# A change to a kernel

A Trainium2 kernel in raw Bass. Each change is traced through the code before it is run; then its result is given, and at the end why.

## The inputs

From the reference program:

~~~python
D_MODEL = 1024
BATCH = 1
SEQ = 1024
DEPTH = 2
A_HEADS = 8
A_HEAD_DIM = 64
A_WIDTH = A_HEADS * A_HEAD_DIM
DILATED_PATTERNS = ((128, 1), (512, 4), (2048, 16))
A_HALF_STEPS = 64
A_BLOCK = 64
REL_BUCKETS = 32
REL_MAX_DISTANCE = 1024
B_HEADS = 4
B_KEY_DIM = 128
B_VAL_DIM = 256
B_K_WIDTH = B_HEADS * B_KEY_DIM
B_V_WIDTH = B_HEADS * B_VAL_DIM
B_GATE_RANK = 16
B_GATE_NORMALIZER = 16.0
C_HEADS = 12
C_HEAD_DIM = 128
C_WIDTH = C_HEADS * C_HEAD_DIM
MIX_WIDTH = A_WIDTH + B_V_WIDTH
AB_IN_WIDTH = 3 * A_WIDTH + 2 * B_K_WIDTH + B_V_WIDTH + 2 * B_GATE_RANK + MIX_WIDTH
C_IN_WIDTH = 5 * C_WIDTH
CHUNK = 32
N_EVEN = (DEPTH + 1) // 2
N_ODD = DEPTH // 2
NORM_EPS = 1e-5
DEEPNORM_ALPHA = (2 * DEPTH) ** 0.25
DEEPNORM_BETA = (8 * DEPTH) ** -0.25
DEPTH_2 = 1
GRID_W = 64
CTX_LEN = 256
CHUNK_2 = 64
CONV_W = 5
POOL_WINDOWS = (2, 4, 8, 16)
POOL_DIM = D_MODEL // 4
POOL_GROUP = POOL_DIM // len(POOL_WINDOWS)
SSD_DIM = 3 * D_MODEL // 8
SSD_HEAD_DIM = 64
EPS = 1e-6
def setup_inputs(seed=0):
    out = dict(first_inputs(seed))
    for name, value in second_inputs(seed + 1).items():
        if name != "x":
            out[name + "_2"] = value
    return out
def setup_inputs(seed=0):
    import zlib
    import numpy as np
    out = dict(_drawn_inputs(seed))
    spreads = {}
    factors = {'gla_gate_up': 2.981,
     'gla_gate_bias': 6.769,
     'gla_norm': 8.0,
     'hgrn_lower_bounds': 8.0,
     'hgrn_norm': 8.0,
     'rel_bias': 8.0,
     'ctx_2': 5.227,
     'c_ctx_2': 7.363,
     'norm1_g_2': 3.071,
     'norm2_g_2': 5.32,
     'pool_scale_2': 6.87,
     'ssd_conv_b_2': 8.0,
     'ssd_d_2': 200.0,
     'ssd_norm_g_2': 5.53,
     'gdn_norm_g_2': 8.0}
    for name, (base, spread) in spreads.items():
        noise = np.random.default_rng([zlib.crc32(name.encode()), seed]).standard_normal(out[name].shape)
        drawn = base * np.exp(spread * noise) if base else spread * noise
        out[name] = __import__('jax').numpy.asarray(drawn.astype(out[name].dtype))
    for name, factor in factors.items():
        out[name] = (out[name] * factor).astype(out[name].dtype)
    return out
~~~

## The kernel

This version passes the check below. Parts that the changes do not touch are left out, as marked.

~~~python
from contextlib import ExitStack
import numpy as np
import concourse.bass as bass
from concourse import mybir
F32 = mybir.dt.float32
I32 = mybir.dt.int32
U32 = mybir.dt.uint32
ALU = mybir.AluOpType
ACT = mybir.ActivationFunctionType
AX_X = mybir.AxisListType.X
P = 128
D = 1024
KB = D // P
SEQ = 1024
BANK = 512
def wait(eng, sem, value):
    if not isinstance(value, int) or value > 0:
        eng.wait_ge(sem, value)
# ... lines 19 to 34 left out
def prologue(nc, tag, src, dst, rel_bias, buckets, vectors, vpad, c, c_ctx, sT, weights, ring, low_w, low_at):
    T = SEQ // P
    with ExitStack() as ctx:
        sb = lambda n, s, d=F32: ctx.enter_context(nc.sbuf_tensor(f"{tag}_{n}", s, d))
        sem = own_semaphores(nc, ctx, tag)
        raw = sb("raw", [P, T, D])
        ident = sb("ident", [P, P])
# ... lines 42 to 49 left out
        bias_loaded, zeroed, made, scaled, stored = sem("bias_loaded"), sem("zeroed"), sem("made"), sem("scaled"), sem("stored")
# ... lines 51 to 138 left out
    u, f, before = 0, 0, 0
# ... lines 140 to 154 left out
def project(nc, tag, jobs, loaded=None):
    W = max(j.width for j in jobs)
    with ExitStack() as ctx:
        sb = lambda n, s, d=F32: ctx.enter_context(nc.sbuf_tensor(f"{tag}_{n}", s, d))
        sem = own_semaphores(nc, ctx, tag)
# ... lines 160 to 238 left out
    def __init__(self, sb, sem, pbank, jobs, slots, ring, banks, stages, lead=0, ready=()):
# ... lines 240 to 361 left out
SNAP1, PLAIN, SNAP21, SNAP22, JOIN22, JOIN21, LAST = range(7)
# ... lines 363 to 373 left out
    def __init__(self, sem, xT, xs, ring, wsum, stage, ps, units, slots, held, lead=0):
# ... lines 375 to 431 left out
        sp.wait_ge(self.added if i in self.BY_DVE else self.moved, self.nth[f])
# ... lines 433 to 508 left out
def project_halves(nc, tag, xT, xs, ring, wsum, stage, units, ahead, low_w, low_out):
    HK = KB // 2
    with ExitStack() as ctx:
        sem = own_semaphores(nc, ctx, tag)
        low = ctx.enter_context(nc.sbuf_tensor(f"{tag}_low", [2 * RANK, 2, BANK], F32))
        ps = [ctx.enter_context(nc.psum_tensor(f"{tag}_ps{b}", [P, BANK], F32)) for b in range(6)]
        ps_l = [ctx.enter_context(nc.psum_tensor(f"{tag}_ps_l{b}", [P, BANK], F32)) for b in range(2)]
# ... lines 516 to 564 left out
CH = 32
NCH = SEQ // CH
FWD, BWD = 0, 1
TILES = SEQ // P
# ... lines 569 to 592 left out
    rows = w.rearrange("(k p) n -> p k n", p=P)
# ... lines 594 to 596 left out
def projected_scan(nc, tag, heads, xT, w, ring, bounds, out, gate_out, spill, q_scale):
# ... lines 598 to 601 left out
    C = heads * P
# ... lines 603 to 607 left out
    STEPS = heads * TILES
    SNAP1, PLAIN, SNAP21, SNAP22, JOIN22, JOIN21, LAST = range(7)
# ... lines 610 to 710 left out
    with ExitStack() as ctx:
        sb = lambda n, s, d=F32: ctx.enter_context(nc.sbuf_tensor(f"{tag}_{n}", s, d))
        sem = own_semaphores(nc, ctx, tag)
        pbank = lambda n: ctx.enter_context(nc.psum_tensor(f"{tag}_{n}", [P, BANK], F32))
# ... lines 715 to 737 left out
        ident = sb("ident", [P, P])
# ... lines 739 to 1189 left out
        def _(act):
            def take(f):
# ... lines 1192 to 1218 left out
                elif i == LAST:
                    act.wait_ge(added, added_at[f - LAST + JOIN21])
# ... lines 1221 to 1235 left out
            def move_keys(h, p):
                act.wait_ge(turned, carried(h, p) + 1)
                wait(act, upd_done, carried(h, max(0, p - 1)))
                act.activation(k_tok[:, p % 2, :, :], ps_a[(TILES * h + p) % 2][:, 0:2 * P].rearrange("p (d c) -> p d c", d=2), ACT.Copy).then_inc(ktok_done, 1)
            def move_out(g):
                act.wait_ge(out_done, g + 1)
                wait(act, stored[g % 2], 32 * (g // 2))
                act.activation(o_stage[:, g % 2, :, :], ps_a[g % 2][:, 2 * P:4 * P].rearrange("p (d c) -> p d c", d=2), ACT.Copy).then_inc(out_moved, 1)
# ... lines 1244 to 1281 left out
def close_layer(nc, tag, x, x_next, xT_next, o, gate, gain, w_out, ln_gain, ln_bias, V, alpha, ahead, attn=None, attn_heads=0):
# ... lines 1283 to 1285 left out
    W = A + WO
    NB = W // P
# ... lines 1288 to 1292 left out
    with ExitStack() as ctx:
        sb = lambda n, s, d=F32: ctx.enter_context(nc.sbuf_tensor(f"{tag}_{n}", s, d))
        sem = own_semaphores(nc, ctx, tag)
        pbank = lambda n: ctx.enter_context(nc.psum_tensor(f"{tag}_{n}", [P, BANK], F32))
# ... lines 1297 to 1299 left out
        ident = sb("ident", [P, P])
        of, ob = sb("of", [P, 2, WO]), sb("ob", [P, WO])
        gt = sb("gt", [P, 2, W])
        xt = sb("xt", [P, 2, D])
# ... lines 1304 to 1326 left out
        summed, squared, gated = sem("summed"), sem("squared"), sem("gated")
# ... lines 1328 to 1350 left out
        def _(sp):
# ... lines 1352 to 1360 left out
            def load_x(i, b):
                wait(sp, z_moved, 2 * i + (b - 1))
                sp.dma_start(xt[:, b, :], x[rows(i, b), :]).then_inc(x_loaded[b], 16)
# ... lines 1364 to 1389 left out
        def _(pool):
# ... lines 1391 to 1394 left out
            def front(i, b):
                n = 2 * i + b
                pool.wait_ge(loaded[b], 32 * i + 32)
                pool.tensor_tensor(of[:, b, :], of[:, b, :], ob[:, :], ALU.add).then_inc(summed, 1)
# ... lines 1399 to 1419 left out
        def _(act):
            act.wait_ge(consts, 1)
            def front(i, b):
# ... lines 1423 to 1428 left out
                act.wait_ge(summed, n + 1)
# ... lines 1430 to 1435 left out
            def move_y(i, b):
                n = 2 * i + b
                for g in range(NB // 4):
                    act.wait_ge(y_turned, 3 * n + g + 1)
                    wait(act, z_made, n)
                    act.activation(yT[:, 4 * g:4 * g + 4, :], ps_y[g][:, :].rearrange("p (j c) -> p j c", j=4), ACT.Copy).then_inc(y_moved, 1)
            def move_x(i, b):
                for h in range(2):
                    act.wait_ge(x_turned, 4 * i + 2 * b + h + 1)
                    act.activation(xT_next[:, 4 * h:4 * h + 4, rows(i, b)],
                                   ps_x[h][:, :].rearrange("p (j c) -> p j c", j=4), ACT.Copy).then_inc(x_moved, 1)
# ... lines 1447 to 1612 left out
def dilated_attention(nc, tag, qT, kT, vpad, vectors, attn, xT, xs, ring, wsum, bg_stage, units, sT, ada_w, ada):
# ... lines 1614 to 1620 left out
    with ExitStack() as ctx:
        sb = lambda n, s, d=F32: ctx.enter_context(nc.sbuf_tensor(f"{tag}_{n}", s, d))
        sem = own_semaphores(nc, ctx, tag)
        pbank = lambda n: ctx.enter_context(nc.psum_tensor(f"{tag}_{n}", [P, BANK], F32))
# ... lines 1625 to 1628 left out
        ident = sb("ident", [P, P])
        s_sb = sb("s_sb", [P, 2, 2, 256])
        pT = sb("pT", [P, 2, 2, 2, P])
        shift = sb("shift", [P, 2, 2])
# ... lines 1633 to 1645 left out
        weighted, summed, row_moved = (sem(n) for n in ("weighted", "summed", "row_moved"))
# ... lines 1647 to 1772 left out
        def _(pe):
# ... lines 1774 to 1804 left out
            def total(u):
# ... lines 1806 to 1808 left out
                pe.matmul(ps_a[0:1, 0:n * ADA_W], ones[:, :], acc[:, u % 2, 0:n, :], start=True, stop=True).then_inc(summed, 1)
# ... lines 1810 to 1825 left out
        def _(dve):
            def bias(g):
# ... lines 1828 to 1839 left out
                dve.tensor_scalar(shift[:, s % 2, :], stage[:, s, P:P + 2], -0.125, None, ALU.mult).then_inc(biased, 1)
            def weigh(u, kb, r):
                if kb == 0 and r == 0:
                    dve.wait_ge(ada_loaded[u % 2], 16 * (u // 2 + 1))
                    wait(dve, summed, u - 1)
# ... lines 1845 to 1872 left out
        def _(act):
# ... lines 1874 to 1881 left out
            def move(g):
# ... lines 1883 to 1886 left out
                act.activation(pT[:, s % 2, :, 0:n, :], ps_t[:, :].rearrange("p (h c q) -> p h c q", h=2, q=P)[:, :, 0:n, :], ACT.Copy).then_inc(p_moved, 1)
            def move_row(u):
                n = rows_of(u)
                act.wait_ge(summed, u + 1)
                wait(act, ada_stored, 16 * u)
                act.activation(row[:, 0:n, :], ps_a[0:1, 0:n * ADA_W].rearrange("p (r c) -> p r c", c=ADA_W), ACT.Copy).then_inc(row_moved, 1)
# ... lines 1893 to 1909 left out
def low_rank_scan(nc, tag, heads, V, qT, kT, vals, lowT, up, gate_bias, out, g_scale, q_scale, xT, jobs):
# ... lines 1911 to 1915 left out
    STEPS = heads * TILES
    LEAD = 4
    C = heads * P
    with ExitStack() as ctx:
        sb = lambda n, s, d=F32: ctx.enter_context(nc.sbuf_tensor(f"{tag}_{n}", s, d))
        sem = own_semaphores(nc, ctx, tag)
        pbank = lambda n: ctx.enter_context(nc.psum_tensor(f"{tag}_{n}", [P, BANK], F32))
        low, ups, shift = sb("low", [2 * CH, SEQ]), sb("ups", [2 * CH, C]), sb("shift", [P, 2, heads])
# ... lines 1924 to 1934 left out
        mask, ident, hold = sb("mask", [P, 2, P]), sb("ident", [P, P]), sb("hold", [1, 2])
# ... lines 1936 to 2218 left out
        def _(act):
            def gates(h, half):
# ... lines 2221 to 2223 left out
                for d in range(2):
                    act.activation(z[:, d, half * BANK:(half + 1) * BANK], ps_z[d][:, :], ACT.Identity, bias=shift[:, d, h:h + 1]).then_inc(z_moved, 1)
# ... lines 2226 to 2243 left out
            def move_keys(h, p):
                act.wait_ge(turned, carried(h, p) + 1)
                wait(act, upd_done, carried(h, max(0, p - 1)))
                act.activation(k_tok[:, p % 2, :, :], ps_k[:, 0:2 * P].rearrange("p (d c) -> p d c", d=2), ACT.Copy).then_inc(ktok_done, 1)
            def move_out(g):
                act.wait_ge(out_done, g + 1)
                wait(act, stored[g % 2], 32 * (g // 2))
                act.activation(o_stage[:, g % 2, :, :], ps_o[:, 0:2 * V].rearrange("p (d c) -> p d c", d=2), ACT.Copy).then_inc(out_moved, 1)
            for d in range(2):
                act.dma_start(ups[rank_rows(d), :], up[d]).then_inc(low_loaded, 16)
                with nc.allow_non_contiguous_dma(reason="a bias for each partition"):
                    act.dma_start(shift[:, d, :], gate_bias[d].rearrange("(c p) -> p c", p=P)).then_inc(low_loaded, 16)
# ... lines 2256 to 2287 left out
def close_and_modulate(nc, tag, x, x_next, hT, context, hcT, o, gate, gain, w_out, ln_gain, ln_bias, alpha, norm_g, ada, ada_bias):
    W = o[0].shape[1]
    H, NB = W // P, W // P
    CT = CTX // P
    LEFT = 640
    with ExitStack() as ctx:
        sb = lambda n, s, d=F32: ctx.enter_context(nc.sbuf_tensor(f"{tag}_{n}", s, d))
        sem = own_semaphores(nc, ctx, tag)
        pbank = lambda n: ctx.enter_context(nc.psum_tensor(f"{tag}_{n}", [P, BANK], F32))
# ... lines 2297 to 2300 left out
        ident = sb("ident", [P, P])
        of, ob, gt = (sb(n, [P, 2, W]) for n in ("of", "ob", "gt"))
        xt, y, yT = sb("xt", [P, 2, D]), sb("y", [P, W]), sb("yT", [P, NB, P])
        z, xn, squares = sb("z", [P, D]), sb("xn", [P, 2, D]), sb("squares", [P, D], mybir.dt.bfloat16)
        scaled, out = sb("scaled", [P, D]), sb("out", [P, D])
# ... lines 2306 to 2318 left out
        (summed, squared, gated, var_done, std_done, opened, y_done, y_turned, y_moved, z_made, z_moved,
         lvar_done, lstd_done, centred, x_done, m_std_done, scaled_done, h_done, h_turned, h_moved) = (sem(n) for n in names)
# ... lines 2321 to 2330 left out
        def _(sp):
# ... lines 2332 to 2337 left out
            def load_x(n):
                wait(sp, z_moved, 2 * (n - 1))
                sp.dma_start(xt[:, n % 2, :], x[n * P:(n + 1) * P, :]).then_inc(x_loaded[n % 2], 16)
# ... lines 2341 to 2351 left out
            scale, shift = slice(D, 2 * D), slice(0, D)
# ... lines 2353 to 2372 left out
        def _(pool):
# ... lines 2374 to 2378 left out
            def total(n):
                b = n % 2
                pool.wait_ge(loaded[b], 32 * (n // 2 + 1))
                pool.tensor_tensor(of[:, b, :], of[:, b, :], ob[:, b, :], ALU.add).then_inc(summed, 1)
# ... lines 2383 to 2399 left out
            def shifted(n):
                c = right if n == FINAL else slice(0, D)
                pool.wait_ge(scaled_done, place[False, n] + 1)
                if n:
                    pool.wait_ge(h_turned, 2 * place[False, n - 1] + 2)
                pool.tensor_tensor(out[:, c], scaled[:, c], m_shift[:, 0, c], ALU.add).then_inc(h_done, 1)
            def shifted_context(t):
                pool.wait_ge(scaled_done, place[True, t] + 1)
                pool.tensor_tensor(ctx_rows[t], scaled[:, :], m_shift[:, 1, :], ALU.add).then_inc(h_done, 1)
# ... lines 2409 to 2420 left out
        def _(act):
# ... lines 2422 to 2425 left out
            def head_norms(n):
                act.wait_ge(summed, n)
# ... lines 2428 to 2437 left out
            def move_y(n):
                for g in range(NB // 4):
                    act.wait_ge(y_turned, 3 * n + g + 1)
                    wait(act, z_made, 2 * n)
                    act.activation(yT[:, 4 * g:4 * g + 4, :], ps_y[g][:, :].rearrange("p (j c) -> p j c", j=4), ACT.Copy).then_inc(y_moved, 1)
# ... lines 2443 to 2448 left out
            def move_h(m):
                context_rows, t = order_h[m]
                dst = hcT if context_rows else hT
                for h in range(2):
                    act.wait_ge(h_turned, 2 * m + h + 1)
                    act.activation(dst[:, 4 * h:4 * h + 4, t * P:(t + 1) * P],
                                   ps_h[h][:, :].rearrange("p (j c) -> p j c", j=4), ACT.Copy).then_inc(h_moved, 1)
# ... lines 2456 to 2484 left out
        def _(pe):
# ... lines 2486 to 2494 left out
            def turn_h(m):
                context_rows, t = order_h[m]
                src = ctx_rows[t] if context_rows else out
                pe.wait_ge(h_done, m + 1)
                if (context_rows, t) == (False, FINAL):
                    pe.wait_ge(h_left, 1)
                for h in range(2):
                    wait(pe, h_moved, 2 * m + h - 1)
                    for j in range(4):
                        k = 4 * h + j
                        last = pe.transpose(ps_h[h][:, j * P:(j + 1) * P], src[:, k * P:(k + 1) * P], ident[:, :])
                    last.then_inc(h_turned, 1)
# ... lines 2507 to 2524 left out
        def _(dve):
# ... lines 2526 to 2561 left out
            def scale(m, rows, row):
                dve.wait_ge(m_std_done, m + 1)
                dve.reciprocal(mrstd[:, :], mstd[:, :])
                wait(dve, h_done, m)
# ... lines 2566 to 2591 left out
            def last_shift():
                dve.wait_ge(h_turned, 2 * place[False, FINAL - 1] + 2)
                dve.drain()
                dve.tensor_tensor(out[:, left], scaled[:, left], m_shift[:, 0, left], ALU.add).then_inc(h_left, 1)
# ... lines 2596 to 2619 left out
class Convolution:
    GROUPS = ((0, 4), (4, 8), (8, 10))
# ... lines 2622 to 2625 left out
        self.taps, self.shift = sb("taps", [P, TAPS, NT]), sb("shift", [P, NT])
        self.acc, self.out, self.stage = sb("acc", [P, 2, CONV_W]), sb("out", [P, 2, CONV_W]), sb("stage", [P, 2, T2, P])
        self.ident, self.makes = ident, makes
# ... lines 2629 to 2649 left out
    def load_taps(self, sp):
        with self.nc.allow_non_contiguous_dma(reason="taps and biases for each partition"):
            for j in range(TAPS):
                sp.dma_start(self.taps[:, j, :], self.w[j].rearrange("(n p) -> p n", p=P)).then_inc(self.w_loaded, 16)
            if self.bias is not None:
                sp.dma_start(self.shift[:, :], self.bias.rearrange("(n p) -> p n", p=P)).then_inc(self.w_loaded, 16)
# ... lines 2656 to 2659 left out
        rows = slice(n * P, (n + 1) * P)
# ... lines 2661 to 2687 left out
    def silu(self, act, n):
# ... lines 2689 to 2693 left out
        act.activation(self.out[:, n % 2, m], self.acc[:, n % 2, m], ACT.Silu,
                       bias=self.shift[:, n:n + 1] if self.bias is not None else 0.0).then_inc(self.out_done, 1)
    def move(self, act, n, g):
# ... lines 2697 to 2700 left out
        act.activation(self.stage[:, n % 2, a:b, :], self.bank(n, g)[:, 0:(b - a) * P].rearrange("p (t c) -> p t c", c=P),
                       ACT.Copy).then_inc(self.moved, 1)
# ... lines 2703 to 2725 left out
        self.raw, self.shift, self.rate = sb("dec_raw", [P, T2, N]), sb("dec_shift", [P, N]), sb("dec_rate", [P, N])
# ... lines 2727 to 2729 left out
        both, total = pbank("dec_ps_both"), pbank("dec_ps_total")
# ... lines 2731 to 2793 left out
def project_and_convolve(nc, tag, ident, mask, by_rows, by_columns, context, weights, at, conv_w, tok, first_jobs, jobs, ahead, *tables):
    PARTS = ((HALO, 0, BANK), (HALO + BANK, BANK, BANK), (CTX_AT, None, CTX))
    PER = 2
    with ExitStack() as ctx:
        sb = lambda n, s, d=F32: ctx.enter_context(nc.sbuf_tensor(f"{tag}_{n}", s, d))
        sem = own_semaphores(nc, ctx, tag)
        pbank = lambda n: ctx.enter_context(nc.psum_tensor(f"{tag}_{n}", [P, BANK], F32))
# ... lines 2801 to 2894 left out
        def _(act):
            def take(n, part):
# ... lines 2897 to 2900 left out
                act.activation(conv.u[:, n % 2, at_u:at_u + span], ps[(3 * n + part) % 2][:, 0:span], ACT.Copy).then_inc(u_moved, 1)
# ... lines 2902 to 2952 left out
STEPS = T2
# ... lines 2954 to 2966 left out
    rows = lambda a: a.rearrange("(t p) c -> p t c", p=P)
# ... lines 2968 to 2970 left out
def ssd_scan(nc, tag, mask, inputs, z, dt, cum, from_start, to_end, whole, logs, y_out):
# ... lines 2972 to 2975 left out
    with ExitStack() as ctx:
        sb = lambda n, s, d=F32: ctx.enter_context(nc.sbuf_tensor(f"{tag}_{n}", s, d))
        sem = own_semaphores(nc, ctx, tag)
        pbank = lambda n: ctx.enter_context(nc.psum_tensor(f"{tag}_{n}", [P, BANK], F32))
# ... lines 2980 to 2984 left out
        inter, both = sb("inter", [P, 2, SW]), sb("both", [P, 2, SW])
# ... lines 2986 to 3199 left out
def gdn_prepare(nc, tag, ident, mask, tok, beta, cum, logs, k_n, qT, kT, H, S, beta_rows, diag, attn_out, jobs, ready, ahead):
# ... lines 3201 to 3203 left out
    with ExitStack() as ctx:
        sb = lambda n, s, d=F32: ctx.enter_context(nc.sbuf_tensor(f"{tag}_{n}", s, d))
        sem = own_semaphores(nc, ctx, tag)
        pbank = lambda n: ctx.enter_context(nc.psum_tensor(f"{tag}_{n}", [P, BANK], F32))
        strict, rows = sb("strict", [P, SUB, SUB]), sb("rows", [P, 2, 2, SUB])
# ... lines 3209 to 3220 left out
        (loaded, consts, squared, std_done, normed, turned, t_moved, r_made, kk_made, kq_made,
         arg_done, kk_moved, exp_done, kq_done, h_done, beta_turned, beta_moved, beta_stored, diag_stored, rows_clear, rows_loaded) = (sem(n) for n in names)
# ... lines 3223 to 3229 left out
        def _(sp):
# ... lines 3231 to 3245 left out
            for k, t in enumerate(TILE_ORDER):
# ... lines 3247 to 3251 left out
                sp.wait_ge(h_done, k + 1)
# ... lines 3253 to 3271 left out
        def _(pool):
# ... lines 3273 to 3288 left out
            for k, t in enumerate(TILE_ORDER):
                pool.wait_ge(exp_done, k + 1)
                pool.wait_ge(kk_moved, 2 * k + 2)
                pool.tensor_tensor(H[:, t, :, :], kk[:, k % 2, :, :], dec[:, k % 2, :, :], ALU.mult).then_inc(h_done, 1)
# ... lines 3293 to 3347 left out
        def _(dve):
# ... lines 3349 to 3372 left out
            def args(k, d):
                t = TILE_ORDER[k]
                dve.wait_ge(r_made, 2 * k + 2 - d)
                if d == 1:
                    wait(dve, h_done, k - 1)
# ... lines 3378 to 3420 left out
        def _(act):
            act.wait_ge(beta_turned, 1)
            act.activation(beta_T[0:2 * T2 * GH, :], ps_t[0][0:2 * T2 * GH, 0:P], ACT.Copy).then_inc(beta_moved, 1)
# ... lines 3424 to 3430 left out
            for k, t in enumerate(TILE_ORDER):
                bg.move(act, LEAD + 3 * k)
                for m, dst in enumerate((qT, kT)):
                    act.wait_ge(turned, 2 * k + m + 1)
                    act.activation(dst[:, :, t * P:(t + 1) * P], ps_t[m][:, 0:PAIRS * P].rearrange("p (g i) -> p g i", g=PAIRS),
                                   ACT.Copy).then_inc(t_moved, 1)
                bg.move(act, LEAD + 3 * k + 1)
                act.wait_ge(kk_made, k + 1)
                wait(act, h_done, k - 1)
                for m in range(2):
                    out = kk[:, k % 2, :, :].rearrange("p (g m) i -> p m g i", m=2)[:, m]
                    act.activation(out, ps_t[m][:, 0:PAIRS * P].rearrange("p (g i) -> p g i", g=PAIRS), ACT.Copy).then_inc(kk_moved, 1)
# ... lines 3443 to 3454 left out
def gdn_base(nc, tag, ident, beta, S, diag, lower_rows, upper_rows, jobs, ready, levels):
    MIDDLE = 4
    PARTS = sum(j.units * j.fills for j in jobs)
    with ExitStack() as ctx:
        sb = lambda n, s, d=F32: ctx.enter_context(nc.sbuf_tensor(f"{tag}_{n}", s, d))
        sem = own_semaphores(nc, ctx, tag)
        pbank = lambda n: ctx.enter_context(nc.psum_tensor(f"{tag}_{n}", [P, BANK], F32))
# ... lines 3462 to 3467 left out
        R, L, E, F, M, nb32, nb64 = levels
# ... lines 3469 to 3549 left out
        def _(act):
            def turn(b):
                act.wait_ge(base_done, b + 1)
                act.activation(S_T[:, b, 0, :, :], S[:, b, 0, :, :].rearrange("p j i -> p i j"), ACT.Copy).then_inc(base_turned[0], 1)
# ... lines 3554 to 3558 left out
def gdn_levels(nc, tag, ident, H, lower_rows, upper_rows, inv_out, xbcT, conv_w, conv_b, xbc, bcT, levels):
    with ExitStack() as ctx:
        sb = lambda n, s, d=F32: ctx.enter_context(nc.sbuf_tensor(f"{tag}_{n}", s, d))
        sem = own_semaphores(nc, ctx, tag)
        pbank = lambda n: ctx.enter_context(nc.psum_tensor(f"{tag}_{n}", [P, BANK], F32))
        R, L, E, F, M, nb32, nb64 = levels
        F_T, X = (sb(n, [P, 2, GH, P]) for n in ("F_T", "X"))
        W = [sb(f"W{d}", [P, 2, GH, P]) for d in range(2)]
# ... lines 3567 to 3580 left out
        bank = lambda b, w=P: b[:, 0:3 * w].rearrange("p (h i) -> p h i", i=w)
# ... lines 3582 to 3632 left out
        def _(pe):
# ... lines 3634 to 3660 left out
            def x64(k):
                for h in range(GH):
                    if h % 3 == 0:
                        pe.wait_ge(m_done, 2 * k + 1 + h // 3 if k + 1 == T2 else 2 * k + 3 + h // 3)
                    last = pe.matmul(ps_a[h // 3][:, (h % 3) * P:(h % 3 + 1) * P], H[:, TILE_ORDER[k], h, :], E[:, k % 2, h, :], start=True, stop=True)
# ... lines 3666 to 3694 left out
        def _(act):
            def place(k):
# ... lines 3697 to 3699 left out
                for q, dst in ((0, F), (1, E), (2, E), (3, F)):
                    half = low if q < 2 else high
                    last = act.activation(dst[quarter(q), k % 2, :, half], ps_p[quarter(q), 0:2 * SUB * GH].rearrange("p (h i) -> p h i", i=2 * SUB), ACT.Copy)
                last.then_inc(p_moved, 1)
            place(0)
            for k in range(T2):
# ... lines 3706 to 3708 left out
                for g in range(2):
# ... lines 3710 to 3713 left out
                    act.activation(F_T[:, k % 2, three(g), :], bank(ps_f[g]), ACT.Copy).then_inc(f_moved, 1)
# ... lines 3715 to 3781 left out
def gdn_scan(nc, tag, inv, attn, tok, k_n, qT, kT, beta, from_start, to_end, whole, gate_ab, norm_g, y_out, next_loads):
    with ExitStack() as ctx:
        sb = lambda n, s, d=F32: ctx.enter_context(nc.sbuf_tensor(f"{tag}_{n}", s, d))
        sem = own_semaphores(nc, ctx, tag)
        pbank = lambda n: ctx.enter_context(nc.psum_tensor(f"{tag}_{n}", [P, BANK], F32))
# ... lines 3787 to 3792 left out
        inter, both = pair("inter", [P, 2, GW]), pair("both", [P, GW])
# ... lines 3794 to 3797 left out
        ps_k, ps_q, ps_n, ps_o = ([pbank(f"ps_{n}{d}") for d in range(2)] for n in "kqno")
# ... lines 3799 to 3801 left out
        kw_done, vb_done, k_made, q_made, resid_done, new_made, new_moved = (both_of(n) for n in
            ("kw_done", "vb_done", "k_made", "q_made", "resid_done", "new_made", "new_moved"))
# ... lines 3804 to 3811 left out
        LAST = STEPS - 1
# ... lines 3813 to 3845 left out
        def _(pool):
# ... lines 3847 to 3857 left out
            def ahead(s):
# ... lines 3859 to 3862 left out
                if s < LAST:
# ... lines 3864 to 3880 left out
            for s in range(STEPS):
                if 0 < s < LAST:
# ... lines 3883 to 3894 left out
            add(LAST)
        @block.tensor
        def _(pe):
            pe.wait_ge(cleared, 1)
            for s in range(STEPS):
# ... lines 3900 to 3905 left out
                if s >= FIRST:
                    for d in DIRS:
                        wait(pe, inter_done[d], s - FIRST)
                        for g in range(PAIRS):
                            last = pe.matmul(ps_q[d][:, g * P:(g + 1) * P], qT[:, g, cols[d]], state[d][:, g * P:(g + 1) * P], start=True, stop=True)
                        last.then_inc(q_made[d], 1)
# ... lines 3912 to 3918 left out
                if s < LAST:
# ... lines 3920 to 3935 left out
        def _(dve):
# ... lines 3937 to 3970 left out
            for s in range(STEPS):
# ... lines 3972 to 3980 left out
                if s >= FIRST:
                    for d in DIRS:
                        c = GC + d * GH
                        dve.wait_ge(q_made[d], s - FIRST + 1)
                        dve.tensor_tensor(by_head(inter[d][:, s % 2, :]), by_head(ps_q[d][:, 0:GW]), spread(from_start[:, order(s, d), c:c + GH], GH, GE), ALU.mult).then_inc(inter_done[d], 1)
# ... lines 3986 to 3988 left out
                if s < LAST:
# ... lines 3990 to 4002 left out
            output(LAST)
            scale(LAST - 1)
            squares(LAST)
            scale(LAST)
        @block.scalar
        def _(act):
# ... lines 4009 to 4014 left out
            for s in range(STEPS):
                for d in DIRS:
# ... lines 4017 to 4019 left out
                    act.activation(new[d][:, :], ps_n[d][:, 0:GW], ACT.Copy).then_inc(new_moved[d], 1)
# ... lines 4021 to 4025 left out
            roots(LAST)
EXPERTS = 16
# ... lines 4028 to 4030 left out
class PoolBranch:
# ... lines 4032 to 4065 left out
        ones, counts, inv, u, part, WIDE = self.ones, self.counts, self.inv, self.u, self.part, self.WIDE
# ... lines 4067 to 4118 left out
    def finish(self, act):
        act.wait_ge(self.loaded, 32)
        for g in range(4):
            for h in range(2):
                act.wait_ge(self.made, 2 * g + h + 1)
                act.activation(self.yT[self.part(g), g // 2, h * BANK:(h + 1) * BANK], self.ps[g % 2][h][self.part(g), :], ACT.Copy,
                               scale=self.scale[self.part(g), g // 2:g // 2 + 1]).then_inc(self.y_done, 1)
def mix_and_route(nc, tag, x, x_next, h, pool_uT, pool_w, pool_scale, spare, y_ssd, y_gdn, w_out, ada, ada_bias, norm_g, router_w, idx, gates, start_weights):
    POOLB = 2
    NY = KB - POOLB
    E = EXPERTS
# ... lines 4130 to 4135 stand in the diff
        pbank = lambda n: ctx.enter_context(nc.psum_tensor(f"{tag}_{n}", [P, BANK], F32))
        w = sb("w", [P, KB, D])
        pT = sb("pT", [P, POOLB, SEQ])
        gate, gain, shift = sb("gate", [P, D]), sb("gain", [P, D]), sb("shift", [P, D])
        y = sb("y", [P, 2, 2, SW])
        xt = sb("xt", [P, 2, D])
        yT = sb("yT", [P, 2, NY, P])
        part = sb("part", [P, 2, D])
        scaled, out = sb("scaled", [P, D]), sb("out", [P, 2, D])
# ... lines 4145 to 4164 stand in the diff
             "h_moved", "l_made", "shifted", "exp_done", "aff_done", "a_turned", "picked", "back"))
        block = ctx.enter_context(nc.Block())
        @block.sync
        def _(sp):
            def load(t):
                rows = slice(t * P, (t + 1) * P)
                wait(sp, summed, t - 1)
                wait(sp, turned, 2 * (t - 1))
                for src, dst in ((y_ssd, y[:, t % 2, 0, :]), (x, xt[:, t % 2, :])):
                    sp.dma_start(dst, src[rows, :]).then_inc(loaded[t % 2], 16)
                for r in range(P // GRID_W):
                    sp.dma_start(y[r * GRID_W:(r + 1) * GRID_W, t % 2, 1, :],
                                 y_gdn.rearrange("(w r) c -> r w c", r=GRID_H)[t * (P // GRID_W) + r]).then_inc(loaded[t % 2], 16)
            branch.load(sp)
            load(0)
            sp.dma_start(w[:, :, :], w_out.rearrange("(k p) n -> p k n", p=P)).then_inc(w_loaded, 16)
            for dst, src in ((gate[:, :], ada[0, GATE:GATE + D]), (out[:, 0, :], ada_bias[GATE:GATE + D])):
                sp.dma_start(dst, row_to_all(src, D)).then_inc(gate_loaded, 16)
# ... lines 4183 to 4189 stand in the diff
                sp.dma_start(x_next[rows, :], part[:, t % 2, :]).then_inc(x_stored[t % 2], 16)
                sp.wait_ge(h_done, t + 1)
                sp.dma_start(h[rows, :], out[:, t % 2, :]).then_inc(h_stored[t % 2], 16)
            load(1)
            for t in range(TILES):
                if t + 2 < TILES:
                    load(t + 2)
                else:
                    start_weights(sp, t + 2 - TILES)
                store(t)
            for b in range(2):
                sp.wait_ge(x_stored[b], 8 * TILES)
                sp.wait_ge(h_stored[b], 8 * TILES)
        @block.gpsimd
        def _(pool):
            make_identity(pool, ident)
# ... lines 4206 to 4211 stand in the diff
            def finish_h(t):
                pool.wait_ge(scaled_done, t + 1)
# ... lines 4214 to 4220 stand in the diff
        @block.tensor
        def _(pe):
            pe.wait_ge(consts, 1)
            def turn(t):
                pe.wait_ge(loaded[t % 2], 16 * (2 + P // GRID_W) * (t // 2 + 1))
                wait(pe, t_moved, 2 * t)
                for g in range(2):
# ... lines 4228 to 4237 left out
                last.then_inc(made, 1)
            def turn_h(t):
                pe.wait_ge(h_done, t + 1)
                wait(pe, h_moved, 2 * t)
                for g in range(2):
                    for j in range(4):
# ... lines 4244 to 4256 stand in the diff
            pe.wait_ge(w_loaded, 16)
            for t in range(TILES):
                mix(t)
                if t + 1 < TILES:
                    turn(t + 1)
# ... lines 4262 to 4271 stand in the diff
            last.then_inc(a_turned, 1)
            pe.wait_ge(picked, 1)
            pe.transpose(ps_h[0][:, 0:ROWS], where_f[:, :], ident[0:ROWS, 0:ROWS])
            pe.transpose(ps_h[0][:, ROWS:2 * ROWS], best_f[:, :], ident[0:ROWS, 0:ROWS]).then_inc(back, 1)
        @block.scalar
        def _(act):
            act.wait_ge(consts, 1)
            def move_y(t):
                for g in range(2):
                    act.wait_ge(turned, 2 * t + g + 1)
                    wait(act, made, t - 1)
                    act.activation(yT[:, t % 2, 3 * g:3 * g + 3, :], ps_t[g][:, 0:3 * P].rearrange("p (j c) -> p j c", j=3),
                                   ACT.Copy).then_inc(t_moved, 1)
            def norm(t):
                b = t % 2
                act.wait_ge(summed, t + 1)
                act.activation(junk[:, :], part[:, b, :], ACT.Square, accum_out=ss[:, b:b + 1])
                act.drain()
                act.activation(std[:, b:b + 1], ss[:, b:b + 1], ACT.Sqrt, scale=1.0 / D, bias=eps[:, 0:1]).then_inc(std_done, 1)
# ... lines 4291 to 4300 stand in the diff
                if t + 1 < TILES:
# ... lines 4302 to 4309 stand in the diff
        def _(dve):
            branch.average(dve)
            dve.wait_ge(gate_loaded, 32)
            dve.tensor_tensor(gate[:, :], gate[:, :], out[:, 0, :], ALU.add)
            dve.drain()
            def modulation():
                added = [hT[:, b, :, :].rearrange("p k c -> p (k c)") for b in range(2)]
                dve.wait_ge(vecs_loaded, 80)
                dve.scalar_tensor_tensor(out=scaled[:, :], in0=scaled[:, :], scalar=1.0, in1=added[0], op0=ALU.add, op1=ALU.add)
                dve.tensor_tensor(shift[:, :], shift[:, :], added[1], ALU.add).then_inc(vecs_done, 1)
                dve.drain()
                dve.tensor_tensor(gain[:, :], gain[:, :], scaled[:, :], ALU.mult)
                dve.drain()
            def gate_part(t):
                dve.wait_ge(made, t + 1)
                wait(dve, x_stored[t % 2], 16 * (t // 2))
                wait(dve, scaled_done, t - 1)
                for g in range(2):
# ... lines 4328 to 4333 stand in the diff
                dve.reciprocal(rstd[:, b:b + 1], std[:, b:b + 1])
                dve.drain()
# ... lines 4336 to 4341 stand in the diff
                    modulation()
                scale(t)
            dve.wait_ge(l_made, TILES)
            logits = ps_l[:, 0:TILES * E].rearrange("p (t e) -> p t e", e=E)
            along = lambda t: t[:, :].rearrange("p (t e) -> p t e", e=1).to_broadcast([P, TILES, E])
            dve.tensor_reduce(top[:, :], logits, AX_X, ALU.max)
            dve.drain()
            dve.tensor_tensor(aff[:, :, :], logits, along(top), ALU.subtract).then_inc(shifted, 1)
# ... lines 4350 to 4355 left out
            over = top[:, :].rearrange("p (c t e) -> p c t e", c=2, e=1).to_broadcast([P, 2, TILES // 2, E])
            for c in range(2):
                last = dve.tensor_tensor(halves[:, :, c * SECOND:c * SECOND + E], by_half(aff[:, :, :])[:, c], over[:, c], ALU.mult)
            last.then_inc(aff_done, 1)
            dve.wait_ge(a_turned, 1)
            dve.tensor_copy(affT[:, :], ps_z[0][0:ROWS, :])
            for r in range(CAP // 8):
                c = slice(8 * r, 8 * r + 8)
                dve.drain()
                dve.max(best[:, c], affT[:, :])
                dve.drain()
                dve.max_index(where[:, c], best[:, c], affT[:, :])
                if r < CAP // 8 - 1:
                    dve.drain()
                    dve.match_replace(affT[:, :], best[:, c], affT[:, :], NINF)
            dve.drain()
            for turned_list, found in ((best_f, best), (where_f, where)):
                dve.tensor_copy(turned_list[0:SECOND, :], found[0:SECOND, :])
                last = dve.tensor_copy(turned_list[SECOND:ROWS, :], found[SECOND:ROWS, ::-1])
            last.then_inc(picked, 1)
            dve.wait_ge(back, 1)
            dve.tensor_copy(lists[:, :, :], ps_h[0][:, 0:2 * ROWS].rearrange("p (n e) -> p n e", n=2))
            dve.drain()
            (at_a, at_b), (best_a, best_b) = ((lists[:, n, 0:E], lists[:, n, SECOND:ROWS]) for n in range(2))
# ... lines 4380 to 4392 left out
    sb = lambda n, s: ctx.enter_context(nc.sbuf_tensor(f"{tag}_{n}", s, F32))
    sem = own_semaphores(nc, ctx, tag)
    wg, wu, wd = sb("wg", [P, 2, KB, FF]), sb("wu", [P, 2, KB, FF]), sb("wd", [P, 2, FF // P, D])
    return (wg, wu, wd, [sem("gu_loaded0"), sem("gu_loaded1")], [sem("d_loaded0"), sem("d_loaded1")])
def experts_and_norm(nc, tag, h, idx, gates, weights, w_gate, w_up, w_down, total, ada, ada_bias, gate_at, gain, out):
    FB = FF // P
    with ExitStack() as ctx:
        sb = lambda n, s, d=F32: ctx.enter_context(nc.sbuf_tensor(f"{tag}_{n}", s, d))
        sem = own_semaphores(nc, ctx, tag)
        pbank = lambda n: ctx.enter_context(nc.psum_tensor(f"{tag}_{n}", [P, BANK], F32))
        ident = sb("ident", [P, P])
# ... lines 4404 to 4420 left out
        names = ("consts", "ready", "vecs_loaded", "idx_set", "turned", "t_moved", "g_made", "u_made", "g_act", "hid_done", "h_turned",
                 "h_moved", "d_made", "y_done", "added", "std_done", "normed")
        (consts, ready, vecs_loaded, idx_set, turned, t_moved, g_made, u_made, g_act, hid_done, h_turned, h_moved,
# ... lines 4424 to 4475 left out
        def _(dve):
# ... lines 4477 to 4483 left out
            def one(i, b, more):
# ... lines 4485 to 4492 left out
                dve.wait_ge(h_turned, n)
# ... lines 4494 to 4516 left out
        def _(act):
            def move_x(n, b):
                for g in range(2):
                    act.wait_ge(turned, 2 * n + g + 1)
                    act.activation(xT[:, b, 4 * g:4 * g + 4, :], ps_t[g][:, :].rearrange("p (j c) -> p j c", j=4), ACT.Copy).then_inc(t_moved, 1)
            def one(i, b, more):
# ... lines 4523 to 4528 left out
                act.wait_ge(h_turned, n + 1)
                act.wait_ge(d_made, n)
                act.activation(hidT[:, :, :], ps_h[:, :].rearrange("p (j c) -> p j c", j=FB), ACT.Copy).then_inc(h_moved, 1)
# ... lines 4532 to 4544 left out
        def _(pe):
# ... lines 4546 to 4554 left out
            def one(i, b, more):
# ... lines 4556 to 4572 left out
                last.then_inc(h_turned, 1)
# ... lines 4574 to 4591 left out
def network(nc, x, w_in_ab, gla_gate_up, gla_gate_bias, gla_norm, w_out_ab, w_in_c, hgrn_bounds, hgrn_norm, w_out_c,
# ... lines 4593 to 4597 left out
    A, B, C = 512, 1024, 1536
# ... lines 4599 to 4602 left out
    with nc.sbuf_tensor("xT", [P, KB, SEQ], F32) as xT:
# ... lines 4604 to 4607 left out
        with nc.sbuf_tensor("sT", [P, KB, 2], F32) as sT:
# ... lines 4609 to 4614 left out
            with ExitStack() as shared:
# ... lines 4616 to 4618 left out
                with nc.sbuf_tensor("l0_low_w", [P, KB, 2 * RANK], F32) as low_w:
# ... lines 4620 to 4625 left out
        with nc.sbuf_tensor("hgrn_ring", [P, 3, KB, 2 * P], F32) as ring:
# ... lines 4627 to 4648 left out
    with ExitStack() as outer, ExitStack() as right:
# ... lines 4650 to 4653 left out
        ident = outer.enter_context(nc.sbuf_tensor("ident", [P, P], F32))
        mask = outer.enter_context(nc.sbuf_tensor("mask", [P, 2, P], F32))
        with nc.sbuf_tensor("hT", [P, KB, SEQ], F32) as hT:
            with nc.sbuf_tensor("hcT", [P, KB, CTX], F32) as hcT:
                close_and_modulate(nc, "end1", x1, x2, hT, ctx_2[0], hcT, hgrn_o, gate_l1, hgrn_norm[0], w_out_c[0], ln_gain[1], ln_bias[1], alpha,
                                   norm1_g_2[0], ada, ada_b_2[0])
                first_w = right.enter_context(nc.sbuf_tensor("gdnp_first_w", [P, KB, P], F32, side="right"))
                with nc.sbuf_tensor("hT_cols", [P, KB, SEQ], F32) as hT_cols:
                    project_and_convolve(nc, "in2", ident, mask, hT, hT_cols, hcT, w, qkv_at, gdn_conv_w_2[0], qkv, [
# ... lines 4663 to 4668 left out
            with ExitStack() as ctx:
# ... lines 4670 to 4672 left out
                with nc.sbuf_tensor("gdn_H", [P, T2, GH, P], F32) as H, ExitStack() as upper:
                    with nc.sbuf_tensor("gdn_S", [P, 2, 2, SUB, SUB], F32) as S, nc.sbuf_tensor("gdnb_first_w", [P, KB, P], F32) as pool_first:
                        gdn_prepare(nc, "gdnp", ident, mask, qkv, beta, cum, logs, k_n, qT, kT, H, S, beta_rows, diag, attn_out, [
                            Job(CHANNEL, hT, SEQ, w, xbc_at, 128, 7, xbcT[:, lat]),
# ... lines 4677 to 4679 left out
                        levels = [level(n, 2, GH, P) for n in ("R", "L", "E", "F")] + [level("M", 2, GH, 2 * SUB)] + [level(n, T2, GH) for n in ("nb32", "nb64")]
                        gdn_base(nc, "gdnb", ident, beta, S, diag, lower_rows, upper_rows, [
                            Job(CHANNEL, hT, SEQ, w, 0, 128, 2, poolT),
                            Job(TOKEN, hT, SEQ, w, 2 * P, 192, 2, z),
                        ], [pool_first], levels)
                    gdn_levels(nc, "gdnl", ident, H, lower_rows, upper_rows, inv_out, xbcT, ssd_conv_w_2[0], ssd_conv_b_2[0], xbc, bcT, levels)
                inputs, loads = ssd_inputs(hT, sb("ssd_bc_T", [P, 4, ROWS2]), xbc, bcT, ssd_d_2[0], ssd_norm_g_2[0])
# ... lines 4687 to 4720 left out
~~~

## The check

Each version is built for the chip and then run in the instruction-level simulator with its race detector on. The run must end, and the outputs must be finite and agree with the reference within bounds. A version can fail by a data race, a semaphore race, a deadlock, NaN or inf, wrong values, a read of memory that it has not written, or a refusal by the build. The simulator fills memory that was never written with NaN and refuses most reads of bytes that still belong to an earlier tile. The race detector takes semaphore waits and drains, with what follows from them, as order. Queue order serves between TensorE's matmuls and transposes, except in the row-tile case below; on another engine it does not order a compute instruction's write after an earlier compute instruction's read, whatever the distance. It also counts as data races, when nothing orders them, two engines on one PSUM bank and 32-partition quadrant, reads included; two matmuls from different row tiles of one tiling mode into one bank and quadrant; and two Pool instructions in which different Q7 cores both read or both write the same 16 partitions, the cores being counted from each operand's start partition. A wait on an engine's compute instruction covers its earlier compute instructions. Most reads of SBUF or PSUM bytes last written under another tensor's name are refused, padding included.

## Change 1, to the kernel above

~~~diff
--- before.py
+++ after.py
@@ -4130,6 +4130,9 @@
     SECOND = 32
     ROWS = SECOND + E
     GATE, SHIFT, SCALE = 2 * D, 3 * D, 4 * D
+    GROUP = 32
+    GROUPS = P // GROUP
+    LAST = TILES - 1
     with ExitStack() as ctx:
         sb = lambda n, s, d=F32: ctx.enter_context(nc.sbuf_tensor(f"{tag}_{n}", s, d))
         sem = own_semaphores(nc, ctx, tag)
@@ -4145,20 +4148,22 @@
         junk = sb("junk", [P, D], mybir.dt.bfloat16)
         ss, std, rstd, eps = (sb(n, [P, 2]) for n in ("ss", "std", "rstd", "eps"))
         hT = sb("hT", [P, 2, KB, P])
-        rw, ident = sb("rw", [P, KB, E]), sb("ident", [P, P])
+        rw, ident = sb("rw", [P, KB, GROUP]), sb("ident", [P, P])
+        sel, quarters = sb("sel", [P, E]), sb("quarters", [P, P])
         aff = sb("aff", [P, TILES, E])
         halves = sb("halves", [P, TILES // 2, SECOND + E])
         top, total = sb("top", [P, TILES]), sb("total", [P, TILES])
-        affT = sb("affT", [ROWS, SEQ // 2])
+        affT = xt[0:ROWS, 0, 0:SEQ // 2]
         best, where = sb("best", [ROWS, CAP]), sb("where", [ROWS, CAP], U32)
         best_f, where_f = sb("best_f", [ROWS, CAP]), sb("where_f", [ROWS, CAP])
         lists, ahead, apart = sb("lists", [P, 2, ROWS]), sb("ahead", [P, E]), sb("apart", [P, E])
         ps_t, ps_z, ps_h = ([pbank(f"ps_{n}{g}") for g in range(2)] for n in "tzh")
-        ps_l = pbank("ps_l")
+        ps_l, ps_q = pbank("ps_l"), pbank("ps_q")
         branch = PoolBranch(nc, sb, sem, pool_uT, pool_w, pool_scale, spare, (ps_z, ps_h), pT)
         w_loaded, gate_loaded, vecs_loaded, rw_loaded, consts = (sem(n) for n in ("w_loaded", "gate_loaded", "vecs_loaded", "rw_loaded", "consts"))
         loaded = [sem("loaded0"), sem("loaded1")]
         x_stored, h_stored = [sem("x_stored0"), sem("x_stored1")], [sem("h_stored0"), sem("h_stored1")]
+        q_made, q_moved, rw_clear = (sem(n) for n in ("q_made", "q_moved", "rw_clear"))
         (vecs_done, turned, t_moved, made, gated, summed, std_done, scaled_done, h_done, h_turned, h_moved, l_made,
          shifted, exp_done, aff_done, a_turned, picked, back) = (sem(n) for n in (
              "vecs_done", "turned", "t_moved", "made", "gated", "summed", "std_done", "scaled_done", "h_done", "h_turned",
@@ -4183,7 +4188,8 @@
             for dst, src in ((scaled[:, :], ada[0, SCALE:SCALE + D]), (hT[:, 0, :, :].rearrange("p k c -> p (k c)"), ada_bias[SCALE:SCALE + D]), (gain[:, :], norm_g),
                              (shift[:, :], ada[0, SHIFT:SHIFT + D]), (hT[:, 1, :, :].rearrange("p k c -> p (k c)"), ada_bias[SHIFT:SHIFT + D])):
                 sp.dma_start(dst, row_to_all(src, D)).then_inc(vecs_loaded, 16)
-            sp.dma_start(rw[:, :, :], router_w.rearrange("(k p) e -> p k e", p=P)).then_inc(rw_loaded, 16)
+            sp.wait_ge(rw_clear, 1)
+            sp.dma_start(rw[:, :, 0:E], router_w.rearrange("(k p) e -> p k e", p=P)).then_inc(rw_loaded, 16)
             def store(t):
                 rows = slice(t * P, (t + 1) * P)
                 sp.wait_ge(summed, t + 1)
@@ -4206,6 +4212,13 @@
             pool.memset(eps[:, :], EPS2)
             pool.drain()
             branch.pad(pool)
+            pool.memset(rw[:, :, :], 0.0).then_inc(rw_clear, 1)
+            pool.memset(sel[:, :], 0.0)
+            pool.drain()
+            for n in range(GROUPS):
+                rows = slice(GROUP * n, GROUP * n + E)
+                pool.tensor_copy(sel[rows, :], ident[rows, rows])
+                pool.drain()
             pool.memset(halves[:, :, :], 0.0)
             pool.drain()
             pool.memset(ident[0:1, 0:1], 1.0).then_inc(consts, 1)
@@ -4214,7 +4227,7 @@
                 wait(pool, h_turned, 2 * (t - 1))
                 wait(pool, h_stored[t % 2], 16 * (t // 2))
                 pool.tensor_tensor(out[:, t % 2, :], scaled[:, :], shift[:, :], ALU.add).then_inc(h_done, 1)
-            for t in range(TILES):
+            for t in range(LAST):
                 pool.wait_ge(gated, t + 1)
                 pool.tensor_tensor(part[:, t % 2, :], part[:, t % 2, :], xt[:, t % 2, :], ALU.add).then_inc(summed, 1)
                 finish_h(t)
@@ -4244,13 +4257,19 @@
                         k = 4 * g + j
                         last = pe.transpose(ps_h[g][:, j * P:(j + 1) * P], out[:, t % 2, k * P:(k + 1) * P], ident[:, :])
                     last.then_inc(h_turned, 1)
-            def logits(t):
+            def by_group(t):
                 pe.wait_ge(h_moved, 2 * t + 2)
                 if t == 0:
                     pe.wait_ge(rw_loaded, 16)
+                wait(pe, q_moved, t)
                 for k in range(KB):
-                    last = pe.matmul(ps_l[:, t * E:(t + 1) * E], hT[:, t % 2, k, :], rw[:, k, :], start=(k == 0), stop=(k == KB - 1))
-                last.then_inc(l_made, 1)
+                    rows = slice(GROUP * (k % GROUPS), GROUP * (k % GROUPS + 1))
+                    last = pe.matmul(ps_q[rows, t % 2 * P:(t % 2 + 1) * P], rw[:, k, :], hT[:, t % 2, k, :],
+                                     start=(k < GROUPS), stop=(k >= KB - GROUPS), skip_group_check=True)
+                last.then_inc(q_made, 1)
+            def logits(t):
+                pe.wait_ge(q_moved, t + 1)
+                pe.matmul(ps_l[:, t * E:(t + 1) * E], quarters[:, :], sel[:, :], start=True, stop=True).then_inc(l_made, 1)
             turn(0)
             branch.project(pe)
             pe.wait_ge(branch.y_done, 8)
@@ -4262,10 +4281,15 @@
                 if t:
                     turn_h(t - 1)
                 if t > 1:
-                    logits(t - 2)
-            logits(TILES - 2)
-            turn_h(TILES - 1)
-            logits(TILES - 1)
+                    by_group(t - 2)
+                if t > 2:
+                    logits(t - 3)
+            by_group(LAST - 1)
+            logits(LAST - 2)
+            turn_h(LAST)
+            logits(LAST - 1)
+            by_group(LAST)
+            logits(LAST)
             pe.wait_ge(aff_done, 1)
             for t in range(TILES // 2):
                 last = pe.transpose(ps_z[0][0:ROWS, t * P:(t + 1) * P], halves[:, t, :], ident[:, :])
@@ -4291,10 +4315,14 @@
             def move_h(t):
                 for g in range(2):
                     act.wait_ge(h_turned, 2 * t + g + 1)
-                    wait(act, l_made, t - 1)
+                    wait(act, q_made, t - 1)
                     if t == 0:
                         act.wait_ge(vecs_done, 1)
                     act.activation(hT[:, t % 2, 4 * g:4 * g + 4, :], ps_h[g][:, :].rearrange("p (j c) -> p j c", j=4), ACT.Copy).then_inc(h_moved, 1)
+            def move_groups(t):
+                act.wait_ge(q_made, t + 1)
+                wait(act, l_made, t)
+                act.activation(quarters[:, :], ps_q[:, t % 2 * P:(t % 2 + 1) * P], ACT.Copy).then_inc(q_moved, 1)
             move_y(0)
             branch.finish(act)
             for t in range(TILES):
@@ -4302,8 +4330,13 @@
                     move_y(t + 1)
                 if t:
                     move_h(t - 1)
+                if t > 1:
+                    move_groups(t - 2)
+                if t == LAST:
+                    move_groups(LAST - 1)
                 norm(t)
-            move_h(TILES - 1)
+            move_h(LAST)
+            move_groups(LAST)
             act.wait_ge(shifted, 1)
             act.activation(aff[:, :, :], aff[:, :, :], ACT.Exp).then_inc(exp_done, 1)
         @block.vector
@@ -4328,6 +4361,9 @@
                     c = slice(g * BANK, (g + 1) * BANK)
                     last = dve.tensor_tensor(part[:, t % 2, c], ps_z[g][:, :], gate[:, c], ALU.mult)
                 last.then_inc(gated, 1)
+                if t == LAST:
+                    dve.drain()
+                    dve.tensor_tensor(part[:, t % 2, :], part[:, t % 2, :], xt[:, t % 2, :], ALU.add).then_inc(summed, 1)
             def scale(t):
                 b = t % 2
                 dve.wait_ge(std_done, t + 1)
@@ -4336,6 +4372,11 @@
                 wait(dve, h_done, t)
                 dve.scalar_tensor_tensor(out=scaled[:, :], in0=part[:, b, :], scalar=rstd[:, b:b + 1], in1=gain[:, :],
                                          op0=ALU.mult, op1=ALU.mult).then_inc(scaled_done, 1)
+                if t == LAST:
+                    wait(dve, h_turned, 2 * (t - 1))
+                    wait(dve, h_stored[b], 16 * (t // 2))
+                    dve.drain()
+                    dve.tensor_tensor(out[:, b, :], scaled[:, :], shift[:, :], ALU.add).then_inc(h_done, 1)
             for t in range(TILES):
                 gate_part(t)
                 if t == 0:
~~~

### Trace

**1. The hunks.** `TILES` = 8 and `E` = 16.
- Constants: `GROUP` = 32, `GROUPS` = 4, `LAST` = 7.
- Buffers: `rw` widens to [128, 8, 32]. `sel` [128, 16] and `quarters` [128, 128] are new. `affT` becomes the view `xt[0:48, 0, 0:512]`.
- New bank `ps_q`; new semaphores `q_made`, `q_moved`, `rw_clear`.
- SP: the `rw` load waits for `rw_clear` and fills columns 0:16.
- Pool: clears `rw` and builds `sel`; its tile loop stops at t = 6.
- PE: `by_group` writes `ps_q`, `logits` becomes one matmul, and the order changes.
- ACT: `move_h` waits on `q_made`; `move_groups` is new.
- DVE: takes tile 7's two adds, incrementing `summed` and `h_done`.

**2. Space.** PSUM holds `ps_t`, `ps_z`, `ps_h` (6 banks), `ps_l` and `ps_q`: 8 of 8. The branch is handed `(ps_z, ps_h)` and no `pbank`. SBUF per partition changes by +512 + 64 + 512 − 2048 bytes, a decrease.

**3. Are `rw` and `sel` written before use?**
- `pool.memset(rw[:, :, :], 0.0).then_inc(rw_clear, 1)` precedes the DMA through `sp.wait_ge(rw_clear, 1)`. PE waits `rw_loaded` 16 at t = 0, which covers both writes.
- `sel` is cleared and drained. Then rows 0:16, 32:48, 64:80 and 96:112 each receive a 16×16 identity block from `ident[rows, rows]`.
- The cores are counted from each start partition, so these copies touch partitions that other cores wrote. A `pool.drain()` stands before the first copy and after each one.
- `make_identity` lies before the drain that follows the `eps` memset. The later `memset(ident[0:1, 0:1], 1.0)` follows further drains and raises `consts`, which PE awaits first.
- The body of `branch.pad` is left out.

**4. Is `by_group` legal, and does it accumulate correctly?** `lhsT` is [128, 32], `rhs` is [128, 128], and the output is 32 partitions × 128 fp32 columns, starting at partition 0, 32, 64, 96 for k % 4 = 0..3. The Trainium skill, "TensorE: Matmul & The Clock Gate", lists these four column positions and ties them to the output's start partition. All eight matmuls use the full 128 rows, so no two row tiles meet.

k = 0..3 have `start=True`, one per quadrant; k = 4..7 add. The Trainium skill, "PSUM — Partial Sum Buffer", states that a first matmul clears the bits of the bank only on the quadrants it writes, and warns against two open groups in one quadrant. Here k = 1 leaves quadrant 0's bits alone, and each quadrant holds one group at a time. What `skip_group_check` does in the builder is not printed.

**5. Values.** `quarters[32n + e, token]` holds the partial logit of blocks n and n + 4 for e < 16, and zero for e ≥ 16, since those `rw` columns are zero. All 128 partitions of the half that is read were written. `quarters.T @ sel` gives [128 tokens, 16] and sums the four partials: the full logit. Each `start=True` on `ps_l` clears bits only, and earlier columns keep their data for the DVE read after `l_made` 8.

**6. Can ACT and PE meet on `ps_q`?** Both halves share one bank, so the `t % 2` alternation protects nothing. `by_group(t)` has `wait(pe, q_moved, t)` and `move_groups(t)` has `act.wait_ge(q_made, t + 1)`. For t = 0 there is no earlier reader. `by_group(1)` needs `q_moved` 1, `by_group(4)` needs 4, `by_group(7)` needs 7, each being the previous copy's completion. The accesses alternate strictly.

**7. `quarters` and `hT`.** `move_groups(t)` waits `l_made` ≥ t, so `logits(t-1)` has read the single buffer; `logits(t)` waits `q_moved` ≥ t + 1. `move_h(t)` overwrites slot t % 2, now last read by `by_group(t-2)`, whose increment makes `q_made` = t − 1. For t = 7 this is 6, from `by_group(5)` on slot 1, matching the wait.

**8. Does the new order deadlock?**
- PE trip 2: `by_group(0)` needs `h_moved` 2, from ACT trip 1. ACT trip 2 runs `move_groups(0)`, then `norm(2)`.
- PE trip 4: `turn_h(3)` needs `h_done` 4, which rests on `norm(3)` of ACT trip 3. `by_group(2)` needs `h_moved` 6 and `q_moved` 2, and `logits(1)` needs `q_moved` 2, all from ACT trip 3.
- ACT trip 7: `move_h(6)` gives `h_moved` 14 and `move_groups(5)` gives `q_moved` 6. `move_groups(6)` needs `q_made` 7 and `l_made` 6. These come from `by_group(6)` and `logits(5)`, both issued before `turn_h(7)`, and they need only those two values.
- Then `norm(7)`, `scale(7)`, `h_done` 8, `turn_h(7)`, `logits(6)`, `move_h(7)` (`h_moved` 16), `by_group(7)`, `move_groups(7)`, `logits(7)`. `l_made` ends at 8 = `TILES`.

The waits of `mix` are left out. The printed waits form no cycle.

**9. Can two engines' increments be confused?** `summed` gets 1..7 from Pool and 8 from DVE. DVE reaches `gate_part(7)` only after `scale(6)` passed `std_done` 7, which follows `norm(6)` and its `summed` ≥ 7. At that point only Pool can have raised it, so 8 comes after 7. For `h_done`, `scale(7)` has `wait(dve, h_done, t)` = 7 ahead of its own increment. Every waited value has one source.

**10. The moved adds and the waits they lost.**
- Pool's `gated` ≥ 8 is replaced by `dve.drain()` between the gating writes of `part[:, 1, :]` and the add.
- `xt[:, 1, :]` of tile 7: `made` 8 comes from `mix(7)`, behind `turn(7)`, which waited `loaded[1]` = 64 × 4 = 256 for two row DMAs plus two plain ones per load.
- `scaled_done` ≥ 8 is replaced by the drain after the `scalar_tensor_tensor`. `shift` was written and drained on DVE.
- `out[:, 1, :]`: `h_turned` 12 covers `turn_h(5)`, and `h_stored[1]` 48 covers the stores of tiles 1, 3, 5. Both waits were carried over.
- All operands are SBUF from partition 0.

**11. Is `xt` slot 0 free when `affT` is written?** Its last writer is `load(6)`; its last reader is Pool's add for t = 6, completed at `summed` 7. Step 9 places all DVE work after `scale(6)` behind that. No load follows, since trips 6 and 7 call `start_weights`. `dve.tensor_copy(affT[:, :], ps_z[0][0:ROWS, :])` writes all 48 × 512 elements under the name `xt` before the drained `max` reads them.

**12. Weighing.** No printed line yields a fault on any schedule. The riskiest new access is the shared bank `ps_q`, closed by `wait(pe, q_moved, t)`. Next come the two-engine `summed` count, closed through `std_done` 7, and the alias `affT`, closed by the same chain. The remaining doubt is a build refusal of the fp32 column-tiled matmul at partition 96 or of its flag, which the printed lines do not indicate. The forecast is that this version passes.

Verdict before the run: it passes the check (chance of passing: 80 in 100).

### Result

The version passed the check. It also gave the right result on a Trainium2 chip.

## Why change 1 passed

A near version failed with a data race:

~~~text
PsumBankConflict: PSUM bank conflict (core 0): PE WRITE(mix_ps_q) and the earlier Activation READ(mix_ps_q) both use PSUM bank 7, partitions 0-31, and nothing orders them: the earlier instruction is Activation instruction #1660 and engine PE is only synchronized with Activation instructions through #1659.
Prior Instruction I-27326 : ACT Activation wait:S[mix_l_made]>=5 out=[dt.float32@mix_quarters_set:[[128, 128], [1, 128]]] in=[dt.float32@mix_ps_q_set+128:[[512, 128], [1, 128]], 0, 1, 0] func=ActivationFunctionType.Copy  update:S[mix_q_moved]++1
[cut]
~~~

From that version to this one:

~~~diff
--- before.py
+++ after.py
@@ -4262,5 +4262,5 @@
                 if t == 0:
                     pe.wait_ge(rw_loaded, 16)
-                wait(pe, q_moved, t - 1)
+                wait(pe, q_moved, t)
                 for k in range(KB):
                     rows = slice(GROUP * (k % GROUPS), GROUP * (k % GROUPS + 1))
~~~

The weakest place is `ps_q`. Its halves, columns 0:128 and 128:256, share one bank on all four quadrants, so the `t % 2` alternation does not keep PE and ScalarE apart. The deciding rule comes from the Trainium skill, "PSUM — Partial Sum Buffer": two engines collide on one bank and quadrant even at disjoint columns. The message applies the same rule.

`wait(pe, q_moved, t)` holds `by_group(t)` until `move_groups(t - 1)` has completed. The near version waits for `t - 1`, which covers only the copy two tiles back.

The message's prior instruction I-27326 waits `mix_l_made>=5` and reads `mix_ps_q_set+128`, which is `move_groups(5)`. The PE write is cut off; it is likely `by_group(6)`, writing columns 0:128 after `q_moved` 5 rather than 6. Its wait on `h_moved` 14 reaches the second copy of `move_h(6)`, issued just before `move_groups(5)`. That fits "through #1659" against #1660.

Other tiles had cover. In the loop, `turn_h(t + 1)` waits for `h_done`, which rests on `norm(t + 1)`, issued after `move_groups(t - 1)`. `by_group(7)` follows `logits(6)` and its `q_moved` 7. On these lines only `by_group(6)` depends on the wait alone. The near version on a chip: not run.

The trace in hindsight. Step 6 decided it: it saw that both halves share one bank and closed the risk with `wait(pe, q_moved, t)`, the line that the near version weakens. It ran t = 0, 1, 4 and 7 and skipped t = 6, the tile where no other printed wait covers the copy. Steps 3, 8 and 10 rested on left-out lines (`branch.pad`, the waits of `mix`), and step 4 on the unprinted meaning of `skip_group_check`. The build accepted the fp32 matmul at partition 96 with its flag, and the chip run gave the right result, which settles step 12's doubt for this kernel.

To carry over. When a change alternates between column halves of one PSUM bank, check that each matmul waits for the latest ScalarE or VectorE read of that bank and quadrant, not merely the last read of its own half. Trace the tiles issued after the loop separately, since reordering there can remove waits that covered the loop's trips.
